# A change to a kernel

A Trainium2 kernel in raw Bass for eight cores. Each change is traced through the code before it is run; then its result is given, and at the end why.

## The inputs

From the reference program:

~~~python
D_MODEL = 2048
BATCH = 4
SEQ = 4096
DEPTH = 1
POOL_WIDTH = D_MODEL // 2
POOL_WINDOWS = (2, 4, 8, 16)
N_POOL_GROUPS = len(POOL_WINDOWS)
POOL_GROUP = POOL_WIDTH // N_POOL_GROUPS
CONV_WIDTH = D_MODEL // 2
CONV_KERNEL = 31
D_FF = ((8 * D_MODEL // 3 + 255) // 256) * 256
N_BRANCHES = 2
IN_WIDTH = POOL_WIDTH + 2 * CONV_WIDTH + N_BRANCHES * D_MODEL
FFN_RESIDUAL_WEIGHT = 0.5
EPS = 1e-6
kernel_name = "gated_pool_conformer_macaron_block"
def setup_inputs(seed: int = 0) -> dict:
    key = jax.random.key(seed)
    ks = jax.random.split(key, 24)
    f32 = jnp.float32
    def nrm(k, shape, fan_in, scale=1.0):
        return (jax.random.normal(k, shape, f32) * (scale * fan_in ** -0.5)).astype(f32)
    def gain(k, shape):
        return (1.0 + 0.02 * jax.random.normal(k, shape, f32)).astype(f32)
    L = DEPTH
    return {
        "x": jax.random.normal(ks[0], (BATCH, SEQ, D_MODEL), f32),
        "ffn1_norm": gain(ks[1], (L, D_MODEL)),
        "ffn1_w_in": nrm(ks[2], (L, D_MODEL, 2 * D_FF), D_MODEL),
        "ffn1_w_out": nrm(ks[3], (L, D_FF, D_MODEL), D_FF),
        "mix_norm": gain(ks[4], (L, D_MODEL)),
        "w_in": nrm(ks[5], (L, D_MODEL, IN_WIDTH), D_MODEL),
        "b_in": (0.02 * jax.random.normal(ks[6], (L, IN_WIDTH), f32)).astype(f32),
        "pool_w_grp": nrm(ks[7], (L, N_POOL_GROUPS, POOL_GROUP, POOL_GROUP), POOL_GROUP),
        "pool_scale": gain(ks[8], (L, POOL_WIDTH)),
        "pool_w_proj": nrm(ks[9], (L, POOL_WIDTH, D_MODEL), POOL_WIDTH),
        "conv_dw": nrm(ks[10], (L, CONV_KERNEL, CONV_WIDTH), CONV_KERNEL),
        "conv_b": (0.02 * jax.random.normal(ks[11], (L, CONV_WIDTH), f32)).astype(f32),
        "conv_ln_g": gain(ks[12], (L, CONV_WIDTH)),
        "conv_ln_b": (0.02 * jax.random.normal(ks[13], (L, CONV_WIDTH), f32)).astype(f32),
        "conv_w_proj": nrm(ks[14], (L, CONV_WIDTH, D_MODEL), CONV_WIDTH),
        "w_out": nrm(ks[15], (L, D_MODEL, D_MODEL), D_MODEL),
        "ffn2_norm": gain(ks[16], (L, D_MODEL)),
        "ffn2_w_in": nrm(ks[17], (L, D_MODEL, 2 * D_FF), D_MODEL),
        "ffn2_w_out": nrm(ks[18], (L, D_FF, D_MODEL), D_FF),
        "final_norm": gain(ks[19], (D_MODEL,)),
    }
~~~

## The kernel

This version passes the check below. Parts that the changes do not touch are left out, as marked.

~~~python
from contextlib import ExitStack
import numpy as np
import concourse.bass as bass
import concourse.mybir as mybir
from concourse.bass_utils import run_bass_kernel_spmd
F32 = mybir.dt.float32
BF16 = mybir.dt.bfloat16
AF = mybir.ActivationFunctionType
ALU = mybir.AluOpType
D = 2048
DFF = 5632
NKD = D // 128
NKF = DFF // 128
# ... lines 14 to 17 left out
HALO = 32
WCOL = T + HALO
NT = TOK_CORE // T
POOLW = 1024
CONVW = 1024
# ... lines 23 to 25 left out
RING = 4
NBANK = 8
C_N1 = 0
C_N2 = C_N1 + NKD
# ... lines 30 to 32 left out
C_PSC = C_BIN + INW // 128
# ... lines 34 to 37 left out
C_MASK = C_CVK + 8 * KCONV
# ... lines 39 to 42 left out
HALVES = [(32, 544), (544, 1056)]
# ... lines 44 to 48 left out
CSLOT = [8, 9, 0, 1, 2, 3, 4, 5]
PLAIN = 2
NB = NKF // 2
NGRP = 2
GB = NB // NGRP
class Sig:
    def __init__(self, name):
        self.name, self.h, self.n, self.turns, self.at = name, None, 0, [], {}
    def put(self, key, by=1, turn=0, first=False):
        self.turns.append((turn, -1 if first else len(self.turns), key, by))
        return self.h, by
    def settle(self):
        n = 0
        for turn, _, key, by in sorted(self.turns, key=lambda x: x[:2]):
# ... lines 63 to 68 left out
class Bank:
    def __init__(self, took):
        self.took, self.held, self.at = took, set(), {}
        self.rewind()
    def rewind(self):
        self.nxt, self.uses = 0, [0] * NBANK
    def give(self, key, d):
        self.at[key] = (d, self.uses[d])
        self.uses[d] += 1
    def before(self, key):
        d, t = self.at[key]
        return self.took[d]["turn", t - 1] if t else None
# ... lines 81 to 84 left out
        self.nxt = (d + 1) % NBANK
        self.at[key] = (d, self.uses[d])
# ... lines 87 to 91 left out
    def put(self, key, part=None, first=False):
        d, t = self.at[key]
        return self.took[d].put((key, part), 1, t, first)
    def read(self, key, part=None):
        return self.took[self.at[key][0]][key, part]
class Counting:
    def matmul(self, *a, **k):
        return self
# ... lines 100 to 103 left out
def emit_program(nc, st, dr):
    def sb(name, shape, dt):
        return st.enter_context(nc.sbuf_tensor(name, shape, dt))
    H = sb("H", [128, NKD, WCOL], BF16)
    BIG = sb("BIG", [128, NPG * PG], F32)
# ... lines 109 to 118 stand in the diff
    banks = [st.enter_context(nc.psum_tensor(f"bank{i}", [128, 512], F32)) for i in range(NBANK)]
    ACTB = BIG[:].bitcast(BF16).rearrange("p (c w) -> p c w", w=WCOL)
    GC = BIG[:, 0:20 * PG].rearrange("p (c w) -> p c w", w=WCOL)
# ... lines 122 to 124 left out
    BIGX = BIG[:].rearrange("p (c w) -> p c w", w=WCOL)
    FLAT = BIG[:].bitcast(BF16)
# ... lines 127 to 132 stand in the diff
    sigs = []
    def sig(name):
        sigs.append(Sig(name))
        return sigs[-1]
# ... lines 137 to 139 left out
    s_prod = sig("products_done")
    s_sum = sig("ones_products_done")
    s_sq, s_h, s_h_even = sig("square_done"), sig("h_written"), sig("h_even_written")
    s_acc, s_acc2 = sig("acc_added"), sig("acc2_added")
    s_root, s_rs = sig("root_done"), sig("inverse_root_done")
# ... lines 145 to 150 stand in the diff
    s_gate, s_merge = sig("gate_sigmoid"), sig("merged")
    s_mean, s_cen, s_lnsq, s_lnr, s_lnn, s_cn = (sig("mean_kept"), sig("centred"), sig("ln_square"),
                                                sig("ln_inverse_root"), sig("ln_scaled"), sig("ln_silu"))
    s_lnroot = sig("ln_root")
    s_ld = {k: sig(f"loaded_{k}") for k in [f"xs{i}" for i in range(4)] + [f"xb{i}" for i in range(22)]
# ... lines 156 to 160 left out
    B = Bank(s_took)
# ... lines 162 to 169 left out
    def uslot(s):
        return BIG[:, (20 + 4 * s) * PG:(24 + 4 * s) * PG].rearrange("p (c w) -> p c w", w=WCOL)
# ... lines 172 to 177 stand in the diff
            full = f == (0, 1)
            self.n, self.nq = (264, 2) if full else (512, 1)
            self.width = self.n * self.nq
            self.base = (0, 528) if full else (32, 544)
        def cols(self, h, q):
            lo = self.base[h] + q * self.n
            return slice(lo, lo + self.n)
        def whole(self, h):
            return slice(self.base[h], self.base[h] + self.width)
        def tmp(self, h, q):
            return slice(h * 528 + q * self.n, h * 528 + q * self.n + self.n)
        def own(self, q):
            return slice(q * self.n, q * self.n + self.n)
# ... lines 191 to 196 stand in the diff
        return pieces[i] if len(pieces) == 3 else (i * 528, i * 528 + 512)
    def home4(j):
        return XS[:, j % 4, :], f"xs{j % 4}"
    def home_hx(j):
# ... lines 201 to 203 left out
    def home_last(j):
# ... lines 205 to 207 left out
    def home_n(j):
# ... lines 209 to 213 left out
    loads, load_no = [], {}
    def w_blocks(wt, nkc, c0, row0=0, key=None):
        load_no[key] = len(loads)
        for kb in range(0, nkc, 16):
            loads.append((wt, row0 + kb, min(16, nkc - kb), c0))
    for tile in range(NT):
        for half in (1, 2):
            for g in range(NGRP):
                for b in range(g * GB, (g + 1) * GB):
# ... lines 223 to 229 stand in the diff
                w_blocks("w_in", NKD, POOLW + b * 256)
                w_blocks("w_in", NKD, POOLW + CONVW + b * 256)
# ... lines 232 to 246 left out
    def tensor(e):
        B.rewind()
        load = {"n": 0}
        def slot():
            n = load["n"]
            load["n"] += 1
            e.wait_ge(*s_ring[n % RING][n])
            return n, ring[n % RING]
# ... lines 255 to 257 left out
        def product(key, nkc, rhs, pieces, ready=None):
            dst = [[B.deal((key, m, i)) for i in range(len(pieces))] for m in range(2)]
            for kb in range(0, nkc, 16):
                nk = min(16, nkc - kb)
                n, w = slot()
                if ready is not None:
                    ready(kb + nk)
                for m in range(2):
                    if kb == 0:
                        for d in dst[m]:
                            free(d)
                    for kc in range(nk):
                        k = kb + kc
                        for (lo, hi), d in zip(pieces, dst[m]):
                            ins = e.matmul(banks[d][:, 0:hi - lo], w[:, kc, m * 128:(m + 1) * 128], rhs(k)[:, lo:hi],
                                           start=(k == 0), stop=(k == nkc - 1))
                    ins.then_inc(*s_prod.put((key, m) if kb + nk == nkc else (key, m, kb)))
                s_prod.put(("slot", n), 0)
        def streamed(key, rhs, pieces, ks, chunk, mid=None):
# ... lines 277 to 309 left out
        def ffn_plain(f, pieces, ready, mid, after0=None):
            for b in range(PLAIN):
                if b == 0:
                    streamed((f, "g", 0), rhs_h, pieces, range(NKD), ready, mid)
                else:
                    product((f, "g", b), NKD, rhs_h, pieces)
# ... lines 316 to 331 stand in the diff
                e.wait_ge(*B.read((key, "X"), "y"))
# ... lines 333 to 341 stand in the diff
            for s, (b, kind, q) in enumerate(hv.steps(g)):
                key = (f, b, kind, q)
                for r, d in roles(key, s % 2, base).items():
                    B.give((key, r), d)
                if q == 0:
                    held[b, kind] = (*slot(), (2 * b + (kind == "u")) % 2)
                n, w, p = held[b, kind]
# ... lines 349 to 383 stand in the diff
                if b == 0:
                    streamed((x, "a", 0), rhs_h, pieces, range(NKD), lambda k: e.wait_ge(*s_h[x, k]), mid)
# ... lines 386 to 393 left out
            def pool_mix(g):
                def ready(k):
# ... lines 396 to 460 left out
        for n, (wt, k0, nk, c0) in enumerate(loads):
# ... lines 462 to 465 left out
    def sync(e):
        xT, outT = dr["xT"], dr["outT"]
        def load_input(t, home, j, key):
            x, h = home(j)
            if t == 0:
                src, dst = rows(xT, j)[:, 0:WCOL], x[:, 0:WCOL]
            else:
                src, dst = rows(xT, j)[:, HALO + t * T:HALO + (t + 1) * T], x[:, HALO:WCOL]
            e.dma_start(out=dst, in_=src).then_inc(*s_ld[h].put((key, j), 16))
        def load(name, home, j, key, lo=HALO):
            x, h = home(j)
            e.dma_start(out=x[:, lo:WCOL], in_=rows(dr[name], j)[:, lo:WCOL]).then_inc(*s_ld[h].put((key, j), 16))
        def store(name, home, j, key, lo=HALO):
# ... lines 479 to 484 left out
        def out_stage(key, name, home, pieces, again, lo=HALO, ahead=4, side=None, read=None):
            for cb in range(8):
                for j in (2 * cb, 2 * cb + 1):
                    e.wait_ge(*added(key, j, len(pieces) - 1))
                    store(name, home, j, key, lo)
                for j in (2 * cb, 2 * cb + 1):
                    if j + ahead < NKD:
                        if read is not None:
                            e.wait_ge(*read(j))
                        e.wait_ge(*s_st[home(j)[1]][key, j])
                        again(j + ahead)
                if side is not None:
                    side(cb)
        def ffn(t, half, source, name, pieces, lo, first):
# ... lines 499 to 511 left out
        for t in range(NT):
            pieces = pieces_of(t)
            lo = pieces[0][0]
# ... lines 515 to 521 stand in the diff
                    load_input(t, home_n, j, (f, "n"))
                for j in range(4):
                    e.wait_ge(*s_xn[f, 12 + j])
                    load("x4", home4, j, "fin")
                for j in range(NKD):
                    e.wait_ge(*s_fin[0, j])
                    out(home4, j, 0, home4(j)[1])
                    if j + 4 < NKD:
                        e.wait_ge(*s_so[home4(j)[1]][0, j])
# ... lines 531 to 536 left out
            out_stage(y1, "x2", home4, pieces, lambda j: load("x2", home4, j, y1, lo), lo,
                      read=lambda j: s_h[("x", t), j])
# ... lines 539 to 548 left out
            e.wait_ge(*s_prod[((x, "y"), 7), 1])
            for j in range(12):
                e.wait_ge(*s_st[home4(j)[1]][(x, "y"), j])
# ... lines 552 to 554 left out
            if t < NT - 1:
                for j in range(2):
                    e.wait_ge(*last_stored(y0, j))
                    load("x4", home_hx, j, y1)
# ... lines 559 to 567 stand in the diff
                            e.wait_ge(*s_h[(t + 1, 1), j])
                            load_input(t + 1, home_hn, j + 2, (f, "next"))
                out_stage(y1, "x4", home_hx, HALVES, lambda j: load("x4", home_hx, j, y1), ahead=2, side=side,
                          read=lambda j: s_sq[f, j])
            else:
# ... lines 573 to 575 left out
                e.wait_ge(*s_act[f, NB - 1])
# ... lines 577 to 595 left out
    def scalar(e):
        def feed(key, j, x, n, prev, gain=None, hkey=None):
            t = n % 4
            if prev is not None:
                e.wait_ge(*prev)
            lo = WCOL - x.shape[1]
            e.activation(out=TMP[t][:, 0:x.shape[1]], in_=x, func=AF.Square).then_inc(*s_sq.put((key, j)))
            if gain is not None:
                e.activation(out=H[:, j, lo:WCOL], in_=x, func=AF.Copy, scale=cst(gain + j)).then_inc(
                    *s_h.put((hkey, j)))
        def roots(key, n, lo0, dst, at=None):
            cuts = [(1024, 1056), (0, 352), (352, 512), (512, 704), (704, 1024)] if lo0 == 0 else [
                (32, 288), (288, 544), (544, 800), (800, 1056)]
            for lo, hi in cuts:
# ... lines 610 to 619 left out
                e.activation(out=dst[:, lo:hi], in_=banks[d][:, off:off + hi - lo], func=AF.Sqrt, bias=cst(C_EPS),
                             scale=1.0 / n).then_inc(*B.put(bkey, ("root", lo)))
        def ffn_in(f, pieces, hook=None):
            hv = Halves(f)
            roots(f, D, pieces[0][0], RS)
            for b in range(PLAIN):
                for m in range(2):
                    for i in range(len(pieces)):
                        a, z = tl(pieces, i)
                        tt = TMP[(2 * b + m) % 4]
                        e.wait_ge(*B.read(((f, "g", b), m, i)))
# ... lines 631 to 633 left out
                    hook()
            e.wait_ge(*s_xn[f, "all"])
# ... lines 636 to 647 stand in the diff
                if r is None:
                    e.wait_ge(*B.read((key, "XY"[m]), "c"))
                    e.activation(out=tt, in_=tt, func=AF.Silu).then_inc(*s_silu.put((f, b, m, h, q)))
                else:
                    d, _ = B.at[key, r]
                    e.activation(out=tt, in_=banks[d][:, 0:hv.n], func=AF.Silu).then_inc(*B.put((key, r), "silu"))
            prev = None
# ... lines 655 to 695 stand in the diff
            roots(x, D, lo0, RS)
            def sigmoid(out, key, m, i, n, col):
                d, _ = B.at[key, m, i]
                e.activation(out=out, in_=banks[d][:, 0:n], func=AF.Sigmoid, bias=cst(col)).then_inc(
                    *B.put((key, m, i)))
            for b in range(4):
                if b >= 2:
                    for m in range(2):
                        j = 2 * b + m
                        e.wait_ge(*s_prod[(x, "a", b), m])
                        for i, (lo, hi) in enumerate(pieces):
                            d, _ = B.at[(x, "a", b), m, i]
# ... lines 708 to 811 left out
        for j in range(NKD):
            x, h = home_n(j)
            e.wait_ge(*s_ld[h][((0, 1), "n"), j])
# ... lines 815 to 817 left out
        for t in range(NT):
# ... lines 819 to 821 left out
            if t:
                def fin():
                    roots(("fin", 0), D, HALO, ACC)
# ... lines 825 to 839 stand in the diff
                        x, h = home_hn(j)
# ... lines 841 to 849 stand in the diff
            def __init__(self, acc, s, key, sqkey, lo, done, tmps):
                self.acc, self.s, self.key, self.sqkey, self.lo, self.done = acc, s, key, sqkey, lo, done
                self.tmps, self.k, self.fed = tmps, 0, 0
            def flush(self):
                lo, n = self.lo, WCOL - self.lo
                while self.k < self.fed:
                    j = self.k
                    if j:
                        in0 = TMP[self.tmps(0)][:, 0:n] if j == 1 else self.acc[:, lo:WCOL]
                        e.wait_ge(*s_sq[self.sqkey, j])
                        if j > 1:
                            e.wait_ge(*self.s[self.key, j - 1])
                        e.tensor_tensor(out=self.acc[:, lo:WCOL], in0=in0, in1=TMP[self.tmps(j)][:, 0:n],
                                        op=ALU.add).then_inc(*self.s.put((self.key, j)))
                        if j == 1:
                            self.s.put((self.key, 0), 0)
                    else:
                        e.wait_ge(*s_sq[self.sqkey, 0])
                    self.k += 1
                    if self.k == NKD:
                        self.s.put(self.done, 0)
# ... lines 871 to 913 left out
        def ffn_operands(f, pieces, gain):
# ... lines 915 to 927 left out
            def order(b, kind):
                for _ in range(share.get((b, kind), 0)):
                    scaled(left.pop(0))
                if (b, kind) == (PLAIN - 1, "u"):
                    e.wait_ge(*s_xn[f, "all"])
                    for name, out, in0, in1, op in (
# ... lines 934 to 936 left out
                        e.tensor_tensor(out=out[:, :, 0:hv.width], in0=in0, in1=in1, op=op).then_inc(
                            *s_op.put((f, name)))
                    weight_sums((f, PLAIN, "g"), "cbaed")
            def rest():
                e.wait_ge(*s_prod[(f, "u", PLAIN - 1), 1])
                for name, k, c in (("S6", 0, R), ("S7", 8, L)):
# ... lines 943 to 962 stand in the diff
            parts = ["cbaed"] if hv.nq == 1 else ["cba", "ed"]
            def difference(key, m):
                _, b, kind, q = key
                r = "XY"[m]
                d, _ = B.at[key, r]
                sn = SN[1 + m][:, hv.own(q)]
                e.wait_ge(*s_prod[key, 7 - m])
                if kind == "g":
                    out = TMP[(2 * b + m) % 4][:, hv.tmp(m, q)]
                    if q == 0 and m == 0:
                        e.wait_ge(*s_act[f, b - 2])
# ... lines 974 to 978 left out
            def product(key, m, h):
                _, b, kind, q = key
                e.tensor_tensor(out=ACTB[:, (2 * b + m) % (2 * GB), hv.cols(h, q)], in0=SN[1 + m][:, hv.own(q)],
                                in1=TMP[(2 * b + m) % 4][:, hv.tmp(h, q)], op=ALU.mult).then_inc(
                                    *s_act.put((f, b, m, h, q)))
            def finish(key):
                _, b, kind, q = key
                for m in range(2):
                    difference(key, m)
                    if kind == "u":
                        e.wait_ge(*B.read((key, "XY"[m]), "c"))
                        e.wait_ge(*s_silu[f, b, m, m, q])
                        product(key, m, m)
                if kind == "u" and q == hv.nq - 1:
                    s_act.put((f, b), 0)
                    hook(b)
# ... lines 995 to 1006 stand in the diff
                    nb, nkind, _ = steps[s + hv.nq - q]
                    weight_sums((f, nb, nkind), parts[q])
                if kind == "u":
                    for m in range(2):
                        e.wait_ge(*B.read((key, "BD"[m]), ("c12", "c21")[m]))
                        e.wait_ge(*B.read(((f, b, "g", q), "BD"[m]), "silu"))
                        product(key, m, 1 - m)
                prev = key
            finish(prev)
        def out_stage(key, home, pieces, scale, acc, loaded, side=None):
            for cb in range(8):
                if acc is not None:
                    acc.flush()
                for m in range(2):
                    j = 2 * cb + m
                    x, h = home(j)
                    e.wait_ge(*s_prod[(key, cb), m])
                    e.wait_ge(*s_ld[h][loaded, j])
                    for i, (a, z) in enumerate(pieces):
                        d, _ = B.at[(key, cb), m, i]
                        e.scalar_tensor_tensor(out=x[:, a:z], in0=banks[d][:, 0:z - a], scalar=scale, in1=x[:, a:z],
                                               op0=ALU.mult, op1=ALU.add).then_inc(*B.put(((key, cb), m, i)))
                    if acc is not None:
# ... lines 1030 to 1035 stand in the diff
            x = ("x", t)
            lo0 = pieces[0][0]
            cv = {"n": 0, "ready": 0, "t": 0.0}
            pe = {"t": 0.0}
            steps = {k: sum(max(hi - lo, 60) / 2400.0 + 0.0022 for lo, hi in p)
# ... lines 1041 to 1232 left out
        for j in range(NKD):
            x, h = home_n(j)
            if j % 2 == 0:
                e.wait_ge(*s_ld[h][((0, 1), "n"), j])
                e.tensor_scalar(out=H[:, j, :], in0=x[:, 0:WCOL], scalar1=cst(C_N1 + j), scalar2=None,
                                op0=ALU.mult).then_inc(*s_h_even.put(((0, 1), j)))
# ... lines 1239 to 1241 left out
        def ffn(f, pieces, gain, home, acc, side, hook):
            order, rest = ffn_operands(f, pieces, gain)
            ffn_plain(f, pieces, order)
# ... lines 1245 to 1260 stand in the diff
            f = (t, 1)
            def hook(b):
# ... lines 1263 to 1266 left out
                elif b <= PLAIN + 8:
                    if b == PLAIN + 1:
                        e.wait_ge(*s_rs[("fin", 0), 800])
                    for j in (2 * (b - PLAIN) - 2, 2 * (b - PLAIN) - 1):
                        x, h = home4(j)
                        e.wait_ge(*s_ld[h]["fin", j])
# ... lines 1273 to 1276 left out
            out_stage((x, "y"), home4, HALVES, 1.0, Acc(ACC, s_acc, x, x, HALO, (t, 2), lambda j: j % 4), x)
            f = (t, 2)
            if t < NT - 1:
                sn = Acc(ACC2, s_acc2, "side", (f, "next"), HALO, (t + 1, 1), lambda j: 2 + j % 2)
                def side(cb):
                    sn.flush()
                    sn.fed = 2 * cb + 2
                    if cb == 7:
                        sn.flush()
                ffn(f, HALVES, C_N3, home_hx, Acc(ACC, s_acc, f, f, HALO, ("fin", t), lambda j: j % 2), side,
                    lambda b: None)
            else:
                ffn(f, HALVES, C_N3, home_last, Acc(ACC, s_acc, f, f, HALO, ("fin", t), lambda j: j % 4), None,
                    lambda b: None)
        inverse(("fin", NT - 1), HALO, ACC)
        e.wait_ge(*s_rs[("fin", NT - 1), 800])
        for j in list(range(4, NKD)) + list(range(4)):
            if j < 4:
                e.wait_ge(*s_ld[f"xb{j}"]["last", j])
# ... lines 1296 to 1332 left out
    def put(col, vec):
        n = vec.shape[0] // 128
        c[:, col:col + n] = vec.reshape(n, 128).T
# ... lines 1336 to 1396 left out
~~~

## The check

Each version is built for the chip and then run in the instruction-level simulator with its race detector on. The run must end, and the outputs must be finite and agree with the reference within bounds. A version can fail by a data race, a semaphore race, a deadlock, NaN or inf, wrong values, a read of memory that it has not written, or a refusal by the build. The simulator fills memory that was never written with NaN and refuses most reads of bytes that still belong to an earlier tile.

## Change 1, to the kernel above

~~~diff
--- before.py
+++ after.py
@@ -109,10 +109,11 @@
     SG = sb("SG", [128, 8 * PG], F32)
     CST = sb("CST", [128, NCST], F32)
     ONES = sb("ONES", [128, 128], F32)
-    TMP = [sb(f"TMP{i}", [128, WCOL], F32) for i in range(4)]
-    RS = sb("RS", [128, WCOL], F32)
+    TMPS = sb("TMP", [128, 4, WCOL], F32)
+    TMP = [TMPS[:, i, :] for i in range(4)]
+    RSA = sb("RS", [128, 2, WCOL], F32)
+    RS, ACC2 = RSA[:, 0, :], RSA[:, 1, :]
     ACC = sb("ACC", [128, WCOL], F32)
-    ACC2 = sb("ACC2", [128, WCOL], F32)
     GH = sb("GH", [128, 8, HALO], F32)
     UH = sb("UH", [128, 8, 16], F32)
     ring = [sb(f"ring{i}", [128, 16, 256], BF16) for i in range(RING)]
@@ -127,6 +128,9 @@
     XN = ACTB[:, 6:22, :]
     E1, E2, E3 = [FLAT[:, (22 + 4 * i) * WCOL:(26 + 4 * i) * WCOL].rearrange("p (k w) -> p k w", w=528)
                   for i in range(3)]
+    TMPB = TMPS[:].rearrange("p c w -> p (c w)").bitcast(BF16).rearrange("p (k w) -> p k w", w=528)
+    RSB = RSA[:].rearrange("p c w -> p (c w)").bitcast(BF16).rearrange("p (k w) -> p k w", w=528)
+    OE = [(TMPB[:, 0:8, :], TMPB[:, 8:16, :], RSB), (E1, E2, E3)]
     WS = [[FLAT[:, 34 * WCOL + (3 * p + i) * 1024:34 * WCOL + (3 * p + i + 1) * 1024].rearrange(
         "p (k c) -> p k c", c=128) for i in range(3)] for p in range(2)]
     SN = [BIG[:, (40 + i) * PG:(41 + i) * PG] for i in range(3)]
@@ -145,6 +149,7 @@
     s_silu, s_act = sig("silu_done"), sig("act_written")
     s_xn, s_op, s_copied, s_ws = (sig("ffn_input_normalised"), sig("operand_summed"), sig("operand_copied"),
                                   sig("weights_summed"))
+    s_less = sig("snapshot_subtracted")
     s_fin = sig("final_norm_done")
     s_norm, s_gsig, s_glu, s_gh = sig("input_normalised"), sig("glu_sigmoid"), sig("glu_done"), sig("glu_halo_kept")
     s_conv, s_pw, s_u, s_uh = sig("conv_done"), sig("pool_window"), sig("pool_input"), sig("pool_halo_kept")
@@ -172,6 +177,8 @@
     def ptile(s):
         return BIG[:, (28 + 4 * s) * PG:(32 + 4 * s) * PG].rearrange("p (c w) -> p c w", w=WCOL)
     def added(key, j, i):
+        if len(key) == 3 and j >= 2:
+            return B.read(((key, j // 2, Halves(key[0]).nq - 1), "XY"[j % 2]), "c")
         return B.read(((key, j // 2), j % 2, i))
     class Halves:
         def __init__(self, f):
@@ -191,6 +198,8 @@
         def steps(self, g):
             return [(b, kind, q) for b in range(max(PLAIN, g * GB), (g + 1) * GB) for kind in "gu"
                     for q in range(self.nq)]
+        def out_steps(self):
+            return [(cb, q) for cb in range(1, 8) for q in range(self.nq)]
     def roles(key, p, base):
         return {r: (base + 4 * p + i) % NBANK for i, r in enumerate("BDXY")}
     def tl(pieces, i):
@@ -223,7 +232,7 @@
                     w_blocks(f"ffn{half}_w_in", NKD, b * 256, 0, ((tile, half), b, "g"))
                     w_blocks(f"ffn{half}_w_in", NKD, DFF + b * 256, 0, ((tile, half), b, "u"))
                 for cb in range(8):
-                    w_blocks(f"ffn{half}_w_out", 2 * GB, cb * 256, 2 * GB * g)
+                    w_blocks(f"ffn{half}_w_out", 2 * GB, cb * 256, 2 * GB * g, (((tile, half), "y", g), cb))
             if half == 2:
                 continue
             for b in range(4):
@@ -316,16 +325,20 @@
                 product((f, "u", b), NKD, rhs_h, pieces)
                 if b == 0 and after0 is not None:
                     after0()
+        def terms(key, r, wt, rhs, n, start, stop, name):
+            d, _ = B.at[key, r]
+            nk = wt.shape[1]
+            for k in range(nk):
+                ins = e.matmul(banks[d][:, 0:n], wt[:, k, :], rhs(k), start=(start and k == 0),
+                               stop=(stop and k == nk - 1), skip_group_check=True)
+            ins.then_inc(*s_prod.put((key, name)))
+        def free_role(key, r):
+            if B.before((key, r)) is not None:
+                e.wait_ge(*B.before((key, r)))
         def ffn_seven(f, g):
             hv = Halves(f)
             base = B.nxt
             held = {}
-            def seven(key, r, wt, rhs, start, stop, name):
-                d, _ = B.at[key, r]
-                for k in range(8):
-                    ins = e.matmul(banks[d][:, 0:hv.n], wt[:, k, :], rhs(k), start=(start and k == 0),
-                                   stop=(stop and k == 7), skip_group_check=True)
-                ins.then_inc(*s_prod.put((key, name)))
             def tail(key):
                 b, kind, q = key[1:]
                 n, w, p = held[b, kind]
@@ -333,9 +346,9 @@
                 e.wait_ge(*s_ws[f, b, kind, "e"])
                 if (b, kind, g) == (PLAIN, "g", 0):
                     e.wait_ge(*s_op[f, "S7"])
-                seven(key, "X", w[:, 8:16, 0:128], lambda k: H[:, 8 + k, hv.cols(0, q)], False, True, 7)
+                terms(key, "X", w[:, 8:16, 0:128], lambda k: H[:, 8 + k, hv.cols(0, q)], hv.n, False, True, 7)
                 e.wait_ge(*s_ws[f, b, kind, "d"])
-                seven(key, "Y", w[:, 0:8, 128:256], lambda k: H[:, k, hv.cols(1, q)], False, True, 6)
+                terms(key, "Y", w[:, 0:8, 128:256], lambda k: H[:, k, hv.cols(1, q)], hv.n, False, True, 6)
                 if q == hv.nq - 1:
                     s_prod.put(("slot", n), 0)
             prev = None
@@ -349,35 +362,98 @@
                 first = s < hv.nq and g == 0
                 if first:
                     e.wait_ge(*s_op[f, "S4"])
-                if B.before((key, "D")) is not None:
-                    e.wait_ge(*B.before((key, "D")))
-                seven(key, "D", w[:, 8:16, 128:256], lambda k: E3[:, k, hv.own(q)], True, False, 4)
+                free_role(key, "D")
+                terms(key, "D", w[:, 8:16, 128:256], lambda k: E3[:, k, hv.own(q)], hv.n, True, False, 4)
                 if first:
                     e.wait_ge(*s_op[f, "S3"])
-                if B.before((key, "B")) is not None:
-                    e.wait_ge(*B.before((key, "B")))
-                seven(key, "B", w[:, 0:8, 0:128], lambda k: E2[:, k, hv.own(q)], True, False, 3)
+                free_role(key, "B")
+                terms(key, "B", w[:, 0:8, 0:128], lambda k: E2[:, k, hv.own(q)], hv.n, True, False, 3)
                 if prev is not None:
                     tail(prev)
                 e.wait_ge(*B.read((key, "B"), "m3"))
                 e.wait_ge(*s_ws[f, b, kind, "c"])
                 if first:
                     e.wait_ge(*s_copied[f, "B22"])
-                seven(key, "B", WS[p][0], lambda k: H[:, 8 + k, hv.cols(1, q)], False, True, 5)
+                terms(key, "B", WS[p][0], lambda k: H[:, 8 + k, hv.cols(1, q)], hv.n, False, True, 5)
                 e.wait_ge(*B.read((key, "D"), "x"))
                 e.wait_ge(*s_ws[f, b, kind, "b"])
                 if first:
                     e.wait_ge(*s_copied[f, "B11"])
-                seven(key, "D", WS[p][1], lambda k: H[:, k, hv.cols(0, q)], False, True, 2)
+                terms(key, "D", WS[p][1], lambda k: H[:, k, hv.cols(0, q)], hv.n, False, True, 2)
                 e.wait_ge(*s_ws[f, b, kind, "a"])
-                seven(key, "X", WS[p][2], lambda k: E1[:, k, hv.own(q)], False, False, 1)
+                terms(key, "X", WS[p][2], lambda k: E1[:, k, hv.own(q)], hv.n, False, False, 1)
                 prev = key
             tail(prev)
+            B.nxt = (base + 4 * (len(hv.steps(g)) % 2)) % NBANK
         def ffn_out(f, g, pieces):
+            y = (f, "y", g)
+            hv = Halves(f)
+            S1, S3, S4 = OE[g]
             def ready(k):
                 e.wait_ge(*s_act[f, g * GB + k // 2 - 1])
-            for cb in range(8):
-                product(((f, "y", g), cb), 2 * GB, lambda k: ACTB[:, k, :], pieces, ready if cb == 0 else None)
+            product((y, 0), 2 * GB, lambda k: ACTB[:, k, :], pieces, ready)
+            base = B.nxt
+            held = {}
+            def more(key, r, m, h, name):
+                cb, q = key[1:]
+                terms(key, r, held[cb, 6][1][:, 0:2 * GB - 16, m * 128:(m + 1) * 128],
+                      lambda k: ACTB[:, 16 + k, hv.cols(h, q)], hv.n, False, True, name)
+            def tail(key):
+                cb, q = key[1:]
+                more(key, "X", 0, 0, "11")
+                more(key, "Y", 1, 1, "22")
+                if q == hv.nq - 1:
+                    s_prod.put(("slot", held[cb, 6][0]), 0)
+            prev = None
+            for s, (cb, q) in enumerate(hv.out_steps()):
+                key = (y, cb, q)
+                p = cb % 2
+                for r, d in roles(key, s % 2, base).items():
+                    B.give((key, r), d)
+                if q == 0:
+                    held[cb, 16] = slot()
+                n, w = held[cb, 16]
+                if s == 0:
+                    e.wait_ge(*s_op[y, "S4"])
+                free_role(key, "D")
+                terms(key, "D", w[:, 8:16, 128:256], lambda k: S4[:, k, hv.own(q)], hv.n, True, False, 4)
+                if s == 0:
+                    e.wait_ge(*s_op[y, "S3"])
+                free_role(key, "B")
+                terms(key, "B", w[:, 0:8, 0:128], lambda k: S3[:, k, hv.own(q)], hv.n, True, False, 3)
+                if prev is not None:
+                    tail(prev)
+                e.wait_ge(*B.read((key, "B"), "m3"))
+                e.wait_ge(*s_ws[y, cb, "c"])
+                terms(key, "B", WS[p][0], lambda k: ACTB[:, 8 + k, hv.cols(1, q)], hv.n, False, False, 5)
+                e.wait_ge(*B.read((key, "D"), "x"))
+                e.wait_ge(*s_ws[y, cb, "b"])
+                terms(key, "D", WS[p][1], lambda k: ACTB[:, k, hv.cols(0, q)], hv.n, False, False, 2)
+                e.wait_ge(*s_ws[y, cb, "a"])
+                if s == 0:
+                    e.wait_ge(*s_op[y, "S1"])
+                terms(key, "X", WS[p][2], lambda k: S1[:, k, hv.own(q)], hv.n, False, False, 1)
+                if q == 0:
+                    held[cb, 6] = slot()
+                e.wait_ge(*B.read((key, "B"), "c12"))
+                more(key, "B", 0, 1, "12")
+                e.wait_ge(*B.read((key, "D"), "c21"))
+                more(key, "D", 1, 0, "21")
+                e.wait_ge(*B.read((key, "X"), "y"))
+                e.wait_ge(*s_ws[y, cb, "e"])
+                if s == 0:
+                    e.wait_ge(*s_op[y, "S7"])
+                terms(key, "X", w[:, 8:16, 0:128], lambda k: ACTB[:, 8 + k, hv.cols(0, q)], hv.n, False, False, 7)
+                e.wait_ge(*s_ws[y, cb, "d"])
+                if s == 0:
+                    e.wait_ge(*s_op[y, "S6"])
+                terms(key, "Y", w[:, 0:8, 128:256], lambda k: ACTB[:, k, hv.cols(1, q)], hv.n, False, False, 6)
+                if q == hv.nq - 1:
+                    s_prod.put(("slot", n), 0)
+                prev = key
+            tail(prev)
+            s_prod.put(((y, 7), 1), 0)
+            B.nxt = (base + 4 * (len(hv.out_steps()) % 2)) % NBANK
         def mixer(t, pieces, mid):
             x = ("x", t)
             for b in range(4):
@@ -515,7 +591,8 @@
             f = (t, 1)
             if t:
                 e.wait_ge(*s_prod[(((0, 2), "y", 1), 7), 1])
-                load_input(t, home_n, 0, (f, "n"))
+                for j in range(12):
+                    load_input(t, home_n, j, (f, "n"))
                 e.wait_ge(*s_sq[(0, 2), 15])
                 for j in (12, 13):
                     e.wait_ge(*s_st[home_hx(j + 2)[1]][((0, 2), "y", 1), j + 2])
@@ -559,9 +636,6 @@
                 for j in range(2):
                     e.wait_ge(*last_stored(y0, 2 + j))
                     load_input(t + 1, home_hn, j, (f, "next"))
-                e.wait_ge(*s_act[f, NB - 1])
-                for j in range(1, 12):
-                    load_input(t + 1, home_n, j, ((t + 1, 1), "n"))
                 def side(cb):
                     for j in (2 * cb, 2 * cb + 1):
                         if j + 2 < NKD:
@@ -636,12 +710,18 @@
             e.wait_ge(*s_prod[(f, "u", PLAIN - 1), 1])
             e.copy(out=H[:, 8:16, hv.whole(1)], in_=XN[:, 8:16, hv.whole(1)]).then_inc(*s_copied.put((f, "B22")))
             e.copy(out=H[:, 0:8, hv.whole(0)], in_=XN[:, 0:8, hv.whole(0)]).then_inc(*s_copied.put((f, "B11")))
+        def snap(hv, key, r, part, sn, scale=1.0):
+            d, _ = B.at[key, r]
+            e.activation(out=SN[sn][:, hv.own(key[-1])], in_=banks[d][:, 0:hv.n], func=AF.Copy,
+                         scale=scale).then_inc(*B.put((key, r), part))
+        def x_to_y(hv, key):
+            if B.before((key, "Y")) is not None:
+                e.wait_ge(*B.before((key, "Y")))
+            dx, dy = B.at[key, "X"][0], B.at[key, "Y"][0]
+            e.activation(out=banks[dy][:, 0:hv.n], in_=banks[dx][:, 0:hv.n], func=AF.Copy).then_inc(
+                *B.put((key, "X"), "y"))
         def ffn_seven(f, g):
             hv = Halves(f)
-            def snap(key, r, part, sn):
-                d, _ = B.at[key, r]
-                e.activation(out=SN[sn][:, hv.own(key[3])], in_=banks[d][:, 0:hv.n], func=AF.Copy).then_inc(
-                    *B.put((key, r), part))
             def gate(key, m, h, r=None):
                 b, q = key[1], key[3]
                 tt = TMP[(2 * b + m) % 4][:, hv.tmp(h, q)]
@@ -655,41 +735,60 @@
             for b, kind, q in hv.steps(g):
                 key = (f, b, kind, q)
                 e.wait_ge(*s_prod[key, 3])
-                snap(key, "B", "m3", 0)
+                snap(hv, key, "B", "m3", 0)
                 if prev is not None and prev[2] == "g":
                     gate(prev, 0, 0)
                     gate(prev, 1, 1)
                 e.wait_ge(*s_prod[key, 5])
                 if prev is not None:
                     e.wait_ge(*(B.read((prev, "Y"), "c") if prev[2] == "g" else s_act[f, prev[1], 1, 1, prev[3]]))
-                snap(key, "B", "c12", 1)
+                snap(hv, key, "B", "c12", 1)
                 if kind == "g":
                     if q == 0:
                         e.wait_ge(*s_act[f, b - 2])
                     gate(key, 0, 1, "B")
                 e.wait_ge(*s_prod[key, 2])
-                snap(key, "D", "c21", 2)
+                snap(hv, key, "D", "c21", 2)
                 if kind == "g":
                     gate(key, 1, 0, "D")
                 e.wait_ge(*s_prod[key, 1])
-                if B.before((key, "Y")) is not None:
-                    e.wait_ge(*B.before((key, "Y")))
-                dx, dy = B.at[key, "X"][0], B.at[key, "Y"][0]
-                e.activation(out=banks[dy][:, 0:hv.n], in_=banks[dx][:, 0:hv.n], func=AF.Copy).then_inc(
-                    *B.put((key, "X"), "y"))
+                x_to_y(hv, key)
                 prev = key
         def y_of(key):
             return (key, "y") if key[0] == "x" else (key, "y", 1)
-        def out_stage(key, home, pieces, gain, hkey, lo=HALO, side=None):
+        def finished(key, cb, home, pieces, gain, hkey, lo, side):
+            for j in (2 * cb, 2 * cb + 1):
+                x, _ = home(j)
+                e.wait_ge(*added(y_of(key), j, len(pieces) - 1))
+                n = j if side is None else 4 * cb + j % 2
+                back = 4 if side is None else 2
+                feed(key, j, x[:, lo:WCOL], n, s_acc[key, j - back] if j >= back else None, gain, hkey)
+            if side is not None:
+                side(cb)
+        def out_stage(key, home, pieces, gain, hkey, lo=HALO):
             for cb in range(8):
-                for j in (2 * cb, 2 * cb + 1):
-                    x, _ = home(j)
-                    e.wait_ge(*added(y_of(key), j, len(pieces) - 1))
-                    n = j if side is None else 4 * cb + j % 2
-                    back = 4 if side is None else 2
-                    feed(key, j, x[:, lo:WCOL], n, s_acc[key, j - back] if j >= back else None, gain, hkey)
-                if side is not None:
-                    side(cb)
+                finished(key, cb, home, pieces, gain, hkey, lo, None)
+        def ffn_out(f, g, home=None, pieces=None, gain=None, hkey=None, lo=HALO, side=None):
+            y = (f, "y", g)
+            hv = Halves(f)
+            prev = None
+            for cb, q in hv.out_steps():
+                key = (y, cb, q)
+                e.wait_ge(*s_prod[key, 3])
+                snap(hv, key, "B", "m3", 0)
+                e.wait_ge(*s_prod[key, 5])
+                if prev is not None:
+                    e.wait_ge(*s_less[prev, 1])
+                snap(hv, key, "B", "c12", 1, -0.5)
+                e.wait_ge(*s_prod[key, 2])
+                snap(hv, key, "D", "c21", 2, -0.5)
+                e.wait_ge(*s_prod[key, 1])
+                x_to_y(hv, key)
+                if g == NGRP - 1 and q == 0:
+                    finished(f, cb - 1, home, pieces, gain, hkey, lo, side)
+                prev = key
+            if g == NGRP - 1:
+                finished(f, 7, home, pieces, gain, hkey, lo, side)
         def mixer(t, pieces):
             x = ("x", t)
             lo0 = pieces[0][0]
@@ -825,15 +924,17 @@
                 ffn_in(f, pieces, fin)
             else:
                 ffn_in(f, pieces)
-            for g in range(NGRP):
-                ffn_seven(f, g)
-            out_stage(f, home4, pieces, C_N2, ("x", t), lo)
+            ffn_seven(f, 0)
+            ffn_out(f, 0)
+            ffn_seven(f, 1)
+            ffn_out(f, 1, home4, pieces, C_N2, ("x", t), lo)
             mixer(t, pieces)
             out_stage(("x", t), home4, HALVES, C_N3, (t, 2))
             f = (t, 2)
             ffn_in(f, HALVES)
-            for g in range(NGRP):
-                ffn_seven(f, g)
+            ffn_seven(f, 0)
+            ffn_out(f, 0)
+            ffn_seven(f, 1)
             if t < NT - 1:
                 def side(cb):
                     for j in (2 * cb, 2 * cb + 1):
@@ -841,9 +942,9 @@
                         e.wait_ge(*s_ld[h][(f, "next"), j])
                         feed((f, "next"), j, x[:, HALO:WCOL], 2 + j % 2,
                              s_acc2["side", j - 2] if j >= 2 else None, C_N1, (t + 1, 1))
-                out_stage(f, home_hx, HALVES, None, None, side=side)
+                ffn_out(f, 1, home_hx, HALVES, side=side)
             else:
-                out_stage(f, home_last, HALVES, None, None)
+                ffn_out(f, 1, home_last, HALVES)
         roots(("fin", NT - 1), D, HALO, ACC)
     def vector(e):
         class Acc:
@@ -943,20 +1044,37 @@
                     e.tensor_tensor(out=H[:, k:k + 8, c], in0=XN[:, k:k + 8, L], in1=XN[:, k:k + 8, R],
                                     op=ALU.add).then_inc(*s_op.put((f, name)))
             return order, rest
-        def weight_sums(pair, which):
-            f, n = pair[0], load_no[pair]
-            w, p = ring[n % RING], (2 * pair[1] + (pair[2] == "u")) % 2
+        def weight_sums(key, which):
+            n = load_no[key]
+            if len(key) == 3:
+                f, b, kind = key
+                w, p, last = ring[n % RING], (2 * b + (kind == "u")) % 2, Halves(f).nq - 1
+                if b == GB:
+                    free = ((f, "y", 0), 6 + (kind == "u"), last)
+                else:
+                    free = (f, b - 1, kind, last) if b > PLAIN else None
+            else:
+                (f, _, g), cb = key
+                w, p, last = ring[n % RING], cb % 2, Halves(f).nq - 1
+                free = (key[0], cb - 2, last) if cb > 2 else (f, (g + 1) * GB - 1, "gu"[p], last)
             a11, a12, a21, a22 = w[:, 0:8, 0:128], w[:, 8:16, 0:128], w[:, 0:8, 128:256], w[:, 8:16, 128:256]
             e.wait_ge(*s_ring[n % RING][n])
             for c in which:
                 out, in0, in1, op = {"c": (WS[p][0], a11, a12, ALU.add), "b": (WS[p][1], a21, a22, ALU.add),
                                      "a": (WS[p][2], a11, a22, ALU.add), "e": (a12, a12, a22, ALU.subtract),
                                      "d": (a21, a21, a11, ALU.subtract)}[c]
-                if c == "c" and pair[1] > PLAIN:
-                    e.wait_ge(*s_prod[(f, pair[1] - 1, pair[2], Halves(f).nq - 1), 1])
+                if c == "c" and free is not None:
+                    e.wait_ge(*s_prod[free, 1])
                 if c == "e":
-                    e.wait_ge(*s_ws[(*pair, "a")])
-                e.tensor_tensor(out=out, in0=in0, in1=in1, op=op).then_inc(*s_ws.put((*pair, c)))
+                    e.wait_ge(*s_ws[(*key, "a")])
+                e.tensor_tensor(out=out, in0=in0, in1=in1, op=op).then_inc(*s_ws.put((*key, c)))
+        def share(key, hv):
+            e.wait_ge(*B.read((key, "B"), "m3"))
+            if B.before((key, "X")) is not None:
+                e.wait_ge(*B.before((key, "X")))
+            dx, dd = B.at[key, "X"][0], B.at[key, "D"][0]
+            e.tensor_tensor(out=banks[dx][:, 0:hv.n], in0=banks[dd][:, 0:hv.n], in1=SN[0][:, hv.own(key[-1])],
+                            op=ALU.add).then_inc(*B.put((key, "D"), "x", True))
         def ffn_seven(f, g, hook):
             hv = Halves(f)
             steps = hv.steps(g)
@@ -995,12 +1113,7 @@
             prev = None
             for s, (b, kind, q) in enumerate(steps):
                 key = (f, b, kind, q)
-                e.wait_ge(*B.read((key, "B"), "m3"))
-                if B.before((key, "X")) is not None:
-                    e.wait_ge(*B.before((key, "X")))
-                dx, dd = B.at[key, "X"][0], B.at[key, "D"][0]
-                e.tensor_tensor(out=banks[dx][:, 0:hv.n], in0=banks[dd][:, 0:hv.n], in1=SN[0][:, hv.own(q)],
-                                op=ALU.add).then_inc(*B.put((key, "D"), "x", True))
+                share(key, hv)
                 if prev is not None:
                     finish(prev)
                 if s + hv.nq - q < len(steps):
@@ -1030,6 +1143,81 @@
                         acc.fed = j + 1
                 if side is not None:
                     side(cb)
+            if acc is not None:
+                acc.flush()
+        def ffn_out(f, g, home, pieces, acc, side):
+            y = (f, "y", g)
+            hv = Halves(f)
+            steps = hv.out_steps()
+            S1, S3, S4 = OE[g]
+            L, R = hv.whole(0), hv.whole(1)
+            a, z = ACTB[:, 0:8, :], ACTB[:, 8:16, :]
+            def quarter(key, r, m, h, name):
+                cb, q = key[1:]
+                d, _ = B.at[key, r]
+                x, _ = home(2 * cb + m)
+                c = hv.cols(h, q)
+                e.wait_ge(*s_prod[key, name])
+                if h == m:
+                    e.wait_ge(*s_less[key, m])
+                e.scalar_tensor_tensor(out=x[:, c], in0=banks[d][:, 0:hv.n], scalar=0.5, in1=x[:, c],
+                                       op0=ALU.mult, op1=ALU.add).then_inc(*B.put((key, r), "c"))
+            def finish(key):
+                quarter(key, "X", 0, 0, "11")
+                quarter(key, "Y", 1, 1, "22")
+                if acc is not None and key[2] == hv.nq - 1:
+                    acc.fed = 2 * key[1] + 2
+            e.wait_ge(*s_act[f, (g + 1) * GB - 1])
+            for name, out, in0, in1, op in (("S4", S4, z[:, :, L], a[:, :, L], ALU.subtract),
+                                            ("S3", S3, a[:, :, R], z[:, :, R], ALU.subtract),
+                                            ("S1", S1, a[:, :, L], z[:, :, R], ALU.add)):
+                e.tensor_tensor(out=out[:, :, 0:hv.width], in0=in0, in1=in1, op=op).then_inc(*s_op.put((y, name)))
+            weight_sums((y, 1), "cba")
+            for m in range(2):
+                x, h = home(m)
+                e.wait_ge(*s_prod[(y, 0), m])
+                e.wait_ge(*s_ld[h][y, m])
+                for i, (lo, hi) in enumerate(pieces):
+                    d, _ = B.at[(y, 0), m, i]
+                    e.scalar_tensor_tensor(out=x[:, lo:hi], in0=banks[d][:, 0:hi - lo], scalar=0.5, in1=x[:, lo:hi],
+                                           op0=ALU.mult, op1=ALU.add).then_inc(*B.put(((y, 0), m, i)))
+            if acc is not None:
+                acc.fed = 2
+            weight_sums((y, 1), "ed")
+            prev = None
+            for s, (cb, q) in enumerate(steps):
+                key = (y, cb, q)
+                share(key, hv)
+                if prev is not None:
+                    finish(prev)
+                if s == 0:
+                    for name, out, in0, in1 in (("S7", z[:, :, L], z[:, :, L], z[:, :, R]),
+                                                ("S6", a[:, :, R], a[:, :, L], a[:, :, R])):
+                        e.tensor_tensor(out=out, in0=in0, in1=in1, op=ALU.add).then_inc(*s_op.put((y, name)))
+                if cb < 7:
+                    weight_sums((y, cb + 1), "cbaed" if hv.nq == 1 else ("cba", "ed")[q])
+                if acc is not None and q == 0:
+                    acc.flush()
+                    if cb > 1 and side is not None:
+                        side(cb - 2)
+                for m in range(2):
+                    x, h = home(2 * cb + m)
+                    c = hv.cols(m, q)
+                    e.wait_ge(*s_ld[h][y, 2 * cb + m])
+                    e.wait_ge(*B.read((key, "BD"[m]), ("c12", "c21")[m]))
+                    e.tensor_tensor(out=x[:, c], in0=SN[1 + m][:, hv.own(q)], in1=x[:, c], op=ALU.add).then_inc(
+                        *s_less.put((key, m)))
+                quarter(key, "B", 0, 1, "12")
+                quarter(key, "D", 1, 0, "21")
+                prev = key
+            if g == 0:
+                weight_sums((f, GB, "g"), "cba")
+            finish(prev)
+            if g == 0:
+                weight_sums((f, GB, "g"), "ed")
+            if side is not None:
+                side(6)
+                side(7)
             if acc is not None:
                 acc.flush()
         def mixer(t, pieces):
@@ -1245,16 +1433,10 @@
             rest()
             for g in range(NGRP):
                 ffn_seven(f, g, hook)
-                def between(cb):
-                    if cb == 6:
-                        weight_sums((f, GB, "g"), "cba")
-                    elif cb == 7:
-                        weight_sums((f, GB, "g"), "ed")
-                y = (f, "y", g)
                 if g == 0:
-                    out_stage(y, home4, pieces, 0.5, None, y, between)
+                    ffn_out(f, g, home4, pieces, None, None)
                 else:
-                    out_stage(y, home, pieces, 0.5, acc, y, side)
+                    ffn_out(f, g, home, pieces, acc, side)
         for t in range(NT):
             pieces = pieces_of(t)
             lo = pieces[0][0]
~~~

### Trace

**Step 1. Hunks in order.**
- Allocation: `TMP[i]` become views of `TMPS`; `RS` and `ACC2` become views of `RSA`. Bytes are equal.
- `TMPB`, `RSB`, `OE`: bf16 views giving the output product S1, S3, S4 operands; g=0 uses TMP/RS/ACC2, g=1 uses E1..E3.
- New signal `s_less`; `added` reads role banks for three-part keys with j >= 2; new `out_steps`; `load_no` keys for `w_out`.
- Tensor: `terms`, `free_role`, a new `B.nxt` after `ffn_seven`, a seven-product `ffn_out`.
- Sync: `home_n` loads 1..11 move behind the last product of (0,2).
- Scalar: `snap`, `x_to_y`, `finished`, `ffn_out`, and `side` called from `finished`.
- Vector: `weight_sums` keys, `share`, `ffn_out`; `between` removed; `side` is now called from `ffn_out`.

**Step 2. Views.** `TMPS` holds 4*1056 fp32 = 8448 bf16 = 16*528, so `TMPB[:, 0:8]` and `[8:16]` fit. `RSA` holds 4224 bf16 = 8*528. The width written is 528 for (0,1) and 512 otherwise. Shapes agree.

**Step 3. Do the g=0 operands overwrite live TMP, RS or ACC2?** The vector engine writes them after `e.wait_ge(*s_act[f, (g + 1) * GB - 1])`, when the gate products that read TMP are done. RS served the normalised input, long finished. ACC2 is next written by `sn` in (0,2), g=1. TMP is next written by scalar gates behind `s_prod[key, 3]` of b=11; TensorE matmuls complete in program order, so the S1 and S3 reads are over. No live data is lost.

**Step 4. In-place S7 and S6.** S7 overwrites `z[:, :, L]`, read earlier by S4 and by `product((y, 0))`. The vector engine waited `s_prod[(y, 0), m]` for both m. S4 finished before product 4, product 3 follows it, and `share` waits the "m3" snapshot taken after product 3. S6 over `a[:, :, R]` is ordered likewise through S3. Products 5 and 2 read z R and a L, which stay unchanged.

**Step 5. Seven-product algebra and banks.** D takes product 4, then X = D + m3 is formed, then D takes 2 and "21", X takes 1, is copied to Y, then takes 7 and "11", and Y takes 6 and "22". The snapshots c12 and c21, scaled by -0.5, cancel the shared part of B and D in the diagonal quarters that `s_less` touches; X and Y hold it too. This matches the `ffn_seven` pattern of `difference`. X and Y are written by another engine and then accumulated with `start` False; the Trainium skill's PSUM page says that needs the written bits set, and earlier matmuls in those banks cover at least `hv.n` columns (352 or more if the three pieces of 1056 are even, against 264; 512 against 512). The piece list itself is left out.

**Step 6. Weight buffers.** `weight_sums((y, 1))` has p=1 and waits (f, 10, "u"); cb=2 waits (f, 10, "g"); cb=3 waits (y, 1). For b=11, g waits cb=6 and u waits cb=7. Parities match every time. Ring slots: cb holds n and n+1, cb+1 needs n+2 and n+3, which replace slots freed by cb-1's last products and its `tail`. No stall there.

**Step 7. Main accumulator in g=1, tile (0,2), nq=1.** Steps run cb = 1..7.
At cb=1 the vector engine has `acc.fed = 2` and `acc.flush()` waits `s_sq[f, 0]` and `[f, 1]`. Scalar makes those in `finished(f, 0)`, after `x_to_y` of cb=1, which needs only `share` and the weight sums, already issued. It proceeds.
At cb=2 `finish(prev)` sets fed to 4; the flush waits squares 2 and 3, from `finished(f, 1)` on scalar at step 2. Square 2 waits `s_acc[f, 0]`, counted with the j=1 add of step 1. This runs too, provided scalar issues both feeds, which precede `side(cb)` in `finished`.

**Step 8. Can the "next" squares and `sn` keep pace?** Scalar side: `finished(f, cb - 1, ...)` ends in `side(cb)`, so:
- step 1: `side(0)` feeds j=0,1 with no accumulator wait;
- step 2: `side(1)` feeds j=2, whose `prev` is `s_acc2["side", j - 2] if j >= 2`, that is `s_acc2["side", 0]`.

Vector side: `if cb > 1 and side is not None: side(cb - 2)`, and each call does `sn.flush()` first, then `sn.fed = 2 * cb + 2`.
- step 1: no call;
- step 2: `side(0)` flushes with fed = 0, adds nothing, then sets fed = 2;
- step 3: `side(1)` flushes j=0,1, and only here is `("side", 1)` incremented, with `("side", 0)` recorded at the same count.

So scalar at step 2 needs what the vector engine does at step 3.

**Step 9. Does the vector engine reach that point without scalar?** Step 3 begins with `share(key, hv)`, whose first line is `e.wait_ge(*B.read((key, "B"), "m3"))` for key (y, 3, 0). That increment comes from scalar's `snap(hv, key, "B", "m3", 0)` at the top of its step 3, behind `finished(f, 1)` in the same queue. Scalar is strict FIFO by the Trainium skill's TensorE page, so the snapshot cannot pass the blocked wait.

The cycle is: scalar step 2 waits for "side" 0; the vector engine's step 3 `share` waits for m3 of step 3; m3 stands behind scalar's wait. TensorE stops as well: product 5 of step 3 waits m3.

**Step 10. Could another line break the cycle?** `sn.flush` is called only inside vector `side`; `acc.flush` concerns `ACC`. `s_acc2["side", 0]` cannot be a zero count: `self.s.put((self.key, 0), 0)` follows the counted put for j == 1. In the earlier form, vector `side(1)` ran at the end of its cb=1 with no m3 dependence between, so the one-call lag was harmless. The new lag of two steps closes the loop. It does not depend on timing.

**Step 11. Remaining places.** The moved `home_n` loads wait for the last product of (0,2), so E1..E3 and the weight sums are no longer in use. In the last tile, sync still has `e.wait_ge(*s_act[f, NB - 1])` before loads that are left out, and `home_last` is left out too; whether they touch E1..E3 cannot be told. That concerns tile 1, after the stop.

**Step 12. Forecast.** Steps 8 and 9 give a certain cycle in (0,2), g=1, between the scalar wait on `s_acc2["side", 0]` and the vector `share` at cb=3, on every schedule. The possible overlap of step 11 would come later. The run is expected to stop in a deadlock.

Verdict before the run: it deadlocks (chance of passing: 4 in 100).

### Result

The version deadlocked.

~~~text
DeadlockException: Deadlock detected!
simulate(): machine quiescent with 5 timeline(s) still parked — deadlock:
  Core 0: ACT waits for DVE, DVE waits for ACT.
  Core 0: ACT is stuck at I-33456 (EventSemaphore, just before kernel.py:676): s_acc2_added (Sem120) is 15 and must be >= 16. DVE I-40361 (TensorTensor, kernel.py:963) would add 1, but comes 25 instructions after I-40336, where DVE is stuck; 14 more instructions would add to it.
  Core 0: DVE is stuck at I-40336 (EventSemaphore, just before kernel.py:1076): s_bank4_taken (Sem110) is 222 and must be >= 223. ACT I-33464 (Activation, kernel.py:715) would add 1, but comes 8 instructions after I-33456, where ACT is stuck; 179 more instructions would add to it.
  Core 0: SP is stuck at I-30293 (EventSemaphore, just before kernel.py:550): s_h_written (Sem117) is 42 and must be >= 43. ACT I-33458 (Activation, kernel.py:678) would add 1, but comes 2 instructions after I-33456, where ACT is stuck; 45 more instructions would add to it.
  Core 0: PE is stuck at I-16390 (EventSemaphore, just before kernel.py:332): s_bank4_taken (Sem110) is 222 and must be >= 223. ACT I-33464 (Activation, kernel.py:715) would add 1, but comes 8 instructions after I-33456, where ACT is stuck; 179 more instructions would add to it.
  Core 0: PL is stuck at I-29484 (EventSemaphore, just before kernel.py:541): s_products_done (Sem114) is 1469 and must be >= 1476. PE I-16399 (Matmult, kernel.py:332) would add 1, but comes 9 instructions after I-16390, where PE is stuck; 1140 more instructions would add to it.
~~~

## Trying a fix

Steps 8 and 9 found this: ACT at 676 is the `feed` wait for "side" 0, `s_acc2_added` 15 of 16; DVE at 1076 is `share` wanting m3, `s_bank4_taken` 222 of 223. Vector `side(cb)` must set `sn.fed` before flushing; squares of that cb are one scalar step old.

~~~diff
--- before.py
+++ after.py
@@ -1462,8 +1462,6 @@
                 sn = Acc(ACC2, s_acc2, "side", (f, "next"), HALO, (t + 1, 1), lambda j: 2 + j % 2)
                 def side(cb):
+                    sn.fed = 2 * cb + 2
                     sn.flush()
-                    sn.fed = 2 * cb + 2
-                    if cb == 7:
-                        sn.flush()
                 ffn(f, HALVES, C_N3, home_hx, Acc(ACC, s_acc, f, f, HALO, ("fin", t), lambda j: j % 2), side,
                     lambda b: None)
~~~

At step s, `side(s - 2)` adds 2s-4 and 2s-3, squared in scalar step s-1, which is what scalar step s awaits. `acc.flush()` before it needs main squares issued ahead of scalar `side`; sync loads need only earlier feeds. Calls 6 and 7 finish all sixteen. The hidden risk is the last tile: loads after `s_act[f, NB - 1]` into `home_last` may overlap E1..E3, the weight sums or SN. Chance of passing: 64 in 100.

The patched version passed the check.

The run confirms the patch on the simulator (not run on a chip). It cures the cycle: each "side" add but the last two comes one call earlier, with no new semaphore or wait target; the merged last flush loses nothing. The forecast's "sync loads need only earlier feeds" is too narrow: the `again` loads also wait for `added` and for `s_sq[f, j]` of the same step's main feeds. Its `home_last` risk rested on left-out lines, and the check reported no fault there.

## Why change 1 failed

The deciding rule comes from the code: an add that another engine awaits must not be issued behind a wait that this engine can satisfy only after its own wait has passed. A wait for something it issues earlier is harmless: the patched adds still stand behind m3 waits of their own and earlier steps. The flush-before-fed lines also stand in the passing kernel. There the vector engine's `out_stage` called `side(1)` at its cb=1 and waited for no scalar snapshot in between. The Trainium skill's TensorE page calls ScalarE and VectorE queues strict FIFO, so a chip would hang too (not run).

The trace in hindsight. Steps 8 and 9 decided it, and the run bore them out.

Step 7's "needs only" is too narrow: the products before `x_to_y` of cb=1 also wait for the operand sums S4, S3 and S1, which the vector engine had issued too, so it still proceeds. Step 3's "ACC2 is next written by `sn`" holds for (0,2) but not for (0,1): after that half, the S4 sum of (0,2), g=0, writes those bytes through `RSB` before `sn` does. No live data is lost by this.

Step 5 assumed even 352-column pieces; the printed `cuts` in `roots` agree with that, but the piece list is left out.

Step 11 rested on left-out loads. Its doubt about `home_last` stayed open in the trace; the patched version keeps those lines, and the simulator reported no fault there. The chip is not settled by that.

To carry over. When a change moves a callback that flushes before it raises its own limit, recount at which step each engine issues the add the other awaits, and check which new waits, here the m3 wait in `share`, lie before that step.
